# A change to a kernel

A Trainium2 kernel in raw Bass. Each change is traced through the code before it is run; then its result is given, and at the end why.

## The inputs

From the reference program:

~~~python
D_MODEL = 1024
BATCH = 1
SEQ = 512
DEPTH = 1
CHUNK = 64
Q_BLOCK = 128
MLA_HEADS = 8
MLA_NOPE = 64
MLA_ROPE = 32
MLA_V = 64
MLA_Q_RANK = 384
MLA_KV_RANK = 256
ROPE_THETA = 10000.0
RWKV_HEADS = 8
RWKV_HEAD = 64
RWKV_WIDTH = RWKV_HEADS * RWKV_HEAD
DECAY_RANK = 64
AAA_RANK = 64
GATE_RANK = 128
GN_EPS = 64e-5
N_GROUPS = 4
EXPERTS_PER_GROUP = 8
N_EXPERTS = N_GROUPS * EXPERTS_PER_GROUP
TOP_K_IN_GROUP = 2
EXPERT_FF = 256
RMS_EPS = 1e-6
N_BRANCHES = 2
NEG_INF = -1e30
MLA_IN = MLA_Q_RANK + MLA_KV_RANK + MLA_ROPE
RWKV_IN = 3 * RWKV_WIDTH + DECAY_RANK + AAA_RANK + GATE_RANK
GATE_IN = N_BRANCHES * D_MODEL
IN_WIDTH = MLA_IN + RWKV_IN + GATE_IN
IN_SPLITS = (MLA_Q_RANK, MLA_Q_RANK + MLA_KV_RANK, MLA_IN, MLA_IN + RWKV_IN)
RWKV_SPLITS = (RWKV_WIDTH, 2 * RWKV_WIDTH, 3 * RWKV_WIDTH, 3 * RWKV_WIDTH + DECAY_RANK, 3 * RWKV_WIDTH + DECAY_RANK + AAA_RANK)
kernel_name = 'hybrid_mla_rwkv7_hmoe_block'
~~~

The reference program's inputs, by name, type and shape:

~~~text
x: float32 [1, 512, 1024]
c: float32 [1, 1024]
positions: int32 [1, 512]
w_ada: float32 [1, 1024, 6144]
b_ada: float32 [1, 6144]
g_pre_mix: float32 [1, 1024]
g_post_mix: float32 [1, 1024]
g_pre_ffn: float32 [1, 1024]
g_post_ffn: float32 [1, 1024]
w_in: float32 [1, 1024, 4512]
g_cq: float32 [1, 384]
w_uq: float32 [1, 384, 768]
g_ckv: float32 [1, 256]
w_ukv: float32 [1, 256, 1024]
w_o_mla: float32 [1, 512, 1024]
mu_shift: float32 [1, 1792]
w_decay_up: float32 [1, 64, 512]
decay_bias: float32 [1, 512]
w_a_up: float32 [1, 64, 512]
a_bias: float32 [1, 512]
w_g_up: float32 [1, 128, 512]
k_k: float32 [1, 512]
k_a: float32 [1, 512]
r_k: float32 [1, 8, 64]
lnx_w: float32 [1, 512]
lnx_b: float32 [1, 512]
w_o_rwkv: float32 [1, 512, 1024]
w_out: float32 [1, 1024, 1024]
w_router_group: float32 [1, 1024, 4]
b_router_group: float32 [1, 4]
w_router_expert: float32 [1, 1024, 32]
b_router_expert: float32 [1, 32]
w_exp_gate: float32 [1, 32, 1024, 256]
w_exp_up: float32 [1, 32, 1024, 256]
w_exp_down: float32 [1, 32, 256, 1024]
~~~

## The kernel

This version passes the check below. Parts that the changes do not touch are left out, as marked.

~~~python
import math
from contextlib import ExitStack
import numpy as np
import concourse.bass as bass
from concourse import mybir
F32 = mybir.dt.float32
I32 = mybir.dt.int32
ALU = mybir.AluOpType
ACT = mybir.ActivationFunctionType
AX = mybir.AxisListType
P = 128
S = 512
D = 1024
NT = S // P
ND = D // P
HEADS = 8
NOPE, ROPE, VD = 64, 32, 64
QR, KVR = 384, 256
RW = 512
NJ = RW // P
ZR = 3 * RW + 64 + 64 + 128
NZ = ZR // P
C_CKV, C_KR, C_ZR = QR, QR + KVR, QR + KVR + ROPE
C_GATE = C_ZR + ZR
NE, NG, EG, FF = 32, 4, 8, 256
ATT_SCALE = 1.0 / math.sqrt(NOPE + ROPE)
RMS_EPS, GN_EPS = 1e-6, 64e-5
DECAY = -math.exp(-0.5)
CH = 128
NC = S // CH
LEVELS = 7
NEG = -1e30
ROPE_THETA = 10000.0
ROUND = 1.5 * 2.0 ** 23
TWO_PI = 2 * math.pi
ROWS = {}
# ... lines 37 to 42 left out
NROWS = _at
def two_pi_parts():
    def short(x, bits):
        m, e = math.frexp(x)
        return math.ldexp(round(m * 2 ** bits) / 2 ** bits, e)
    a = short(TWO_PI, 11)
    b = short(TWO_PI - a, 11)
    return a, b, float(np.float32(TWO_PI - a - b))
def job_list():
    jobs = ["par", "ada0", "ada1", "ada2", "ada3"]
    jobs += [f"xT{j}" for j in range(ND)]
    jobs += ["cq0", "cq1", "cq2", "cqss", "ckv0", "ckv1", "ckvss", "kr", "krs"]
    jobs += ["ada4"]
    jobs += [f"z{j}" for j in range(0, 4)] + ["ada5"]
    jobs += [f"z{j}" for j in range(4, 8)] + ["ada6"]
    jobs += [f"z{j}" for j in range(8, 12)] + ["ada7"]
    jobs += ["z12", "z13"]
    for t in range(2):
        jobs += [f"qr{t}", f"qs{t}"]
    jobs += [f"qn{j}" for j in range(4)] + [f"kn{j}" for j in range(4)] + [f"v{i}" for i in range(NT)]
    jobs += [f"ada{c}" for c in range(8, 12)]
    units = [(h, q) for h in range(HEADS) for q in range(NT)]
    for u in range(len(units) + 2):
        if u < len(units):
            jobs.append("s%d_%d" % units[u])
        if u >= 2:
            h, q = units[u - 2]
            jobs.append(f"t{h}_{q}")
            if q == NT - 1:
                jobs.append(f"o{h}")
    jobs += [f"uw{j}" for j in range(NJ)] + [f"ua{j}" for j in range(NJ)] + [f"ug{j}" for j in range(NJ)]
    jobs += [f"kss{j}" for j in range(NJ)] + [f"bon{j}" for j in range(NJ)]
    for c in range(NC):
        for g in range(2):
            jobs += [f"mr{c}_{g}_{b}" for b in range(2)]
            jobs += [f"nr{c}_{g}_{b}" for b in range(2)]
        jobs += [f"tok{c}_{n}" for n in range(3)]
        jobs += [f"x{c}_{g}" for g in range(2)]
        for l in range(1, LEVELS):
            jobs += [f"p{c}_{l}_{g}" for g in range(2)]
            if l < LEVELS - 1:
                jobs += [f"dx{c}_{l}_{g}" for g in range(2)]
            jobs += [f"dt{c}_{l}_{g}" for g in range(2)]
        jobs += [f"rhs{c}_{g}" for g in range(2)] + [f"sa{c}"] + [f"y{c}_{g}" for g in range(2)]
        if c < NC - 1:
            jobs += [f"st{c}"]
    jobs += [f"gm{j}" for j in range(NJ)] + [f"gv{j}" for j in range(NJ)]
    for hf in range(2):
        for k in ("ga", "gb", "om", "or"):
            jobs += [f"{k}{hf}_{j}" for j in range(4)]
    jobs += [f"yo{i}_{n}" for i in range(NT) for n in range(2)]
    jobs += [f"hT{j}" for j in range(ND)]
    jobs += [f"lg{i}" for i in range(NT)]
    return jobs
def layer(nc, I, out):
    JOBS = {n: i for i, n in enumerate(job_list())}
    TP1, TP2, TP3 = two_pi_parts()
    with ExitStack() as ctx:
        arena = ctx.enter_context(nc.sbuf_tensor("arena", [P, 206 * 256], F32))
        ps = ctx.enter_context(nc.psum_tensor("ps", [P, 8, 512], F32))
        def at(kb, *shape):
            n = 1
            for s in shape:
                n *= s
            v = arena[:, int(kb * 256):int(kb * 256) + n]
            if len(shape) == 1:
                return v
            names = [chr(97 + i) for i in range(len(shape))]
            return v.rearrange(f"p ({' '.join(names)}) -> p {' '.join(names)}", **dict(zip(names, shape)))
        sems = {}
        def sem(name):
            if name not in sems:
                sems[name] = ctx.enter_context(nc.semaphore(name))
            return sems[name]
        psum_full = [sem(f"psum_full{b}") for b in range(8)]
        psum_free = [sem(f"psum_free{b}") for b in range(8)]
        SLOT, NSLOT = 16, 3
        HT = at(48, ND, S)
        X = at(64, NT, D)
        SQ = at(64, 5, S)
        Q, K, V = at(64, HEADS, S), at(80, HEADS, S), at(96, NT, RW)
        CQ, CKV, KR, KRS = at(104, 3, S), at(110, 2, S), at(114, S), at(116, S)
        OT = at(118, NJ, S)
        ZS = at(126, NZ, S)
        RAW = at(154, 4, S + 1)
        PROWS = at(104, P)
        IDXP, IDXF, IDXX = (at(k, P).bitcast(I32) for k in (104.5, 105, 105.5))
        POSI = at(106, S).bitcast(I32)
        ACC = at(163, 2, S)
        TR = at(167, 5, S)
        SWK = at(180, 8, 32)
        COS, SIN = at(181, S), at(183, S)
        PR, PT = at(163, 3, S), at(169, 2, NT, S)
        AR = at(64, NJ, NC, 2, CH)
        CUM = KT = at(80, NJ, S)
        RESET = BT = at(88, NJ, S)
        G, SW, AA = at(96, NJ, S), at(104, NJ, S), at(154, NJ, S)
        T1, KK = at(163, NJ, S), at(171, NJ, S)
        RZ, KZ, VZ = ZS[:, 0:4], ZS[:, 4:8], ZS[:, 8:12]
        XI, XT, SA = at(104, HEADS, CH), at(108, HEADS, CH), at(112, HEADS, VD)
        BTOK, KTOK, VTOK, ST = at(114, RW), at(116, RW), at(150, RW), at(152, NJ, VD)
        TOK = [BTOK, KTOK, VTOK]
        MOFF = at(154, 2, HEADS, CH)
        MR, NR = at(163, HEADS, 2 * CH), at(171, HEADS, 2 * CH)
        P1, RHS = at(179, HEADS, CH), at(183, HEADS, VD)
        BONUS, YT = RZ, KZ
        GA, GB, MIX = at(163, 4, S), at(171, 4, S), at(80, ND, S)
        XN2, YACC, JUNK = at(126, NT, D), at(142, NT, D), at(104, D)
        ACTT, SIL, TUP = at(80, 2, 2, S), at(88, 2, 2, S), at(108, S)
        IDENT, XU, MASKS, MASK2 = at(185, P), at(185.5, P), at(186, LEVELS, P), at(189.5, 2, P)
        BO, BOM, ONES, PAR = at(190.5, P), at(191, P), at(191.5, P), at(192, P)
        GROW = at(192.5, 2, D)
        COLS = at(200.5, 160)
        MODA1, MODB1, MODA2, MODB2 = (COLS[:, 8 * i:8 * i + 8] for i in range(4))
        OMKA, SS2, RS2, SIGN = COLS[:, 32:36], COLS[:, 36:40], COLS[:, 40:44], COLS[:, 44:45]
        SSY, SS4 = COLS[:, 48:56], COLS[:, 56:60]
        SILC, SS, RSTD = COLS[:, 64:72], COLS[:, 72:76], COLS[:, 76:80]
        RSUM, RINV = COLS[:, 96:128], COLS[:, 128:160]
        WR = at(201.25, ND, 36)
        MX, NMX = at(202.5, 32), at(202.75, 32)
        MID, FDEC = at(203, NJ, NC), at(203.25, NJ, NC)
        COMB = at(203.5, NT, NE)
        BR = at(204, 36)
        LOGITS = at(163, NT, 36)
        GHOT, GEXP = at(164, NT, NG), at(164.25, NT, NG)
        EIN, ETMP, HOT1, HOT2 = (at(164.5 + 0.25 * k, NT, EG) for k in range(4))
        GMX, PSEL, EMX1, EMX2, E21, W1, TMX, DUM = (at(165.5 + 0.0625 * k, NT) for k in range(8))
        RANKW, CB = at(166, 8), at(166.25, 2, NT)
        EW = [(at(24 * s, ND, FF), at(24 * s + 8, ND, FF), at(24 * s + 16, 2, D)) for s in range(2)]
        def par(v, j=None):
            a, k = ROWS[v]
            return PAR[:, a:a + k] if j is None else PAR[:, a + j:a + j + 1]
        def wsrc(w, c0, n, k=ND):
            return w[:, c0:c0 + n].rearrange("(k p) n -> p k n", p=P)
        W = {n: I[n][0] for n in ("w_ada", "w_in", "w_uq", "w_ukv", "w_o_mla", "w_o_rwkv", "w_out")}
# ... lines 178 to 187 left out
        for hf in range(2):
# ... lines 189 to 193 left out
        SEQ = {n: i for i, (n, _, _) in enumerate(items)}
        NPARTS = {"uq": 12, "ukv": 4, "ups": 3, "oo0": 2, "oo1": 2}
# ... lines 196 to 204 left out
        def wbuf(name, *shape):
            return at(SLOT * (SEQ[name] % NSLOT), *shape)
        def wait_weights(eng, name):
            i = SEQ[name]
            eng.wait_ge(sem(f"w_landed{i % NSLOT}"), landed[i])
        def full(eng, job):
            n = JOBS[job]
            eng.wait_ge(psum_full[n % 8], n // 8 + 1)
        def bank_of(job):
            return JOBS[job] % 8
        def bank(job):
            return ps[:, JOBS[job] % 8, :]
        block = ctx.enter_context(nc.Block())
        LAST_JOB = {"cq": "cq2", "kv": "krs", "r": "z3", "k": "z7", "vv": "z11", "wag": "z13", "uq": "qn3",
                    "ukv": "v3", "ups": "ug3", "ga0": "ga0_3", "ga1": "ga1_3", "gb0": "gb0_3", "gb1": "gb1_3",
                    "oo0": "or0_3", "oo1": "or1_3", "wo0": "yo3_0", "wo1": "yo3_1"}
        UNITS = [(h, q) for h in range(HEADS) for q in range(NT)]
        BASE = [sum(1 for n in JOBS.values() if n % 8 == b) for b in range(8)]
        N0 = len(JOBS)
        def MOE_SEQ(n):
            return sum(1 for m in range(N0, n) if m % 8 == n % 8)
        def drained(eng, job):
            n = JOBS[job]
            eng.wait_ge(psum_free[n % 8], n // 8 + 1)
        def flat(name):
            v = I[name]
            return v.rearrange("a h c -> a (h c)") if len(v.shape) == 3 else v
        @block.sync
        def _(sp):
            for name, (a, k) in ROWS.items():
                sp.dma_start(PROWS[a:a + k, :], flat(name).rearrange("a (k p) -> (a k) p", p=P)).then_inc(sem("rows_landed"), 16)
            sp.dma_start(POSI, I["positions"].partition_broadcast(P).rearrange("p a s -> p (a s)")).then_inc(sem("pos_landed"), 16)
            sp.dma_start(X, I["x"][0].rearrange("(i p) d -> p i d", p=P)).then_inc(sem("x_landed"), 16)
            for i, (name, who, src) in enumerate(items):
# ... lines 239 to 270 left out
                if name == "ada3":
                    sp.dma_start(GROW[:, 0, :], I["g_post_mix"].partition_broadcast(P).rearrange("p a s -> p (a s)")).then_inc(sem("grow_landed"), 16)
                    sp.dma_start(GROW[:, 1, :], I["g_post_ffn"].partition_broadcast(P).rearrange("p a s -> p (a s)")).then_inc(sem("grow_landed"), 16)
                    sp.dma_start(WR[:, :, 0:NG], wsrc(I["w_router_group"][0], 0, NG)).then_inc(sem("wr_landed"), 16)
                    sp.dma_start(WR[:, :, NG:], wsrc(I["w_router_expert"][0], 0, NE)).then_inc(sem("wr_landed"), 16)
                    sp.dma_start(BR[0:1, 0:NG], I["b_router_group"]).then_inc(sem("wr_landed"), 16)
                    sp.dma_start(BR[0:1, NG:], I["b_router_expert"]).then_inc(sem("wr_landed"), 16)
            full(sp, f"y{NC - 1}_1")
            sp.dma_start(X, I["x"][0].rearrange("(i p) d -> p i d", p=P)).then_inc(sem("x_landed"), 16)
            full(sp, "yo3_1")
            with sp.Fori(0, NE // 2) as i:
                for s in range(2):
                    last = N0 + 12 * s + 11
                    sp.wait_ge(psum_full[last % 8], BASE[last % 8] + 3 * i + MOE_SEQ(last) - 2)
                    e = i * 2 + s
                    ew = sem(f"expert_landed{s}")
                    sp.dma_start(EW[s][0], I["w_exp_gate"][0, bass.ds(e, 1)].rearrange("a (k p) n -> p (a k) n", p=P)).then_inc(ew, 16)
                    sp.dma_start(EW[s][1], I["w_exp_up"][0, bass.ds(e, 1)].rearrange("a (k p) n -> p (a k) n", p=P)).then_inc(ew, 16)
                    sp.dma_start(EW[s][2], I["w_exp_down"][0, bass.ds(e, 1)].rearrange("a (k p) n -> p (a k) n", p=P)).then_inc(ew, 16)
            for i in range(NT):
                sp.wait_ge(sem("out_ready"), i + 1)
                sp.dma_start(out[0, i * P:(i + 1) * P, :], X[:, i, :]).then_inc(sem("out_stored"), 16)
            sp.wait_ge(sem("out_stored"), 16 * NT)
        @block.gpsimd
        def _(pool):
            step = [0]
            def link(ins):
                step[0] += 1
                ins.then_inc(sem("pool_step"), 1)
                pool.wait_ge(sem("pool_step"), step[0])
            nc.gpsimd.iota(IDXP, [[0, P]], base=0, channel_multiplier=1).then_inc(sem("iota"), 1)
            pool.wait_ge(sem("iota"), 1)
            nc.gpsimd.iota(IDXF, [[1, P]], base=0, channel_multiplier=0).then_inc(sem("iota"), 1)
            pool.wait_ge(sem("iota"), 2)
            nc.gpsimd.memset(ONES, 1.0).then_inc(sem("ones"), 1)
            pool.wait_ge(sem("ones"), 1)
            link(nc.gpsimd.memset(RAW[:, :, 0:1], 0.0))
            wait_weights(pool, "kv")
            kv = wbuf("kv", ND, 288)
            link(nc.gpsimd.tensor_copy(SWK[:, :, 0:16], kv[:, :, 272:288]))
            nc.gpsimd.tensor_copy(SWK[:, :, 16:32], kv[:, :, 256:272]).then_inc(sem("swk"), 1)
            pool.wait_ge(sem("swk"), 1)
            full(pool, "z0")
            link(nc.gpsimd.memset(Q[96:100], 1.0))
            link(nc.gpsimd.affine_select(out=Q[96:100], in_=Q[96:100], compare_op=ALU.is_ge, fill=0.0, base=0,
                                        pattern=[[0, HEADS], [1, S]], channel_multiplier=-P))
            link(nc.gpsimd.affine_select(out=Q[96:100], in_=Q[96:100], compare_op=ALU.is_ge, fill=0.0, base=63,
                                        pattern=[[0, HEADS], [-1, S]], channel_multiplier=P))
            link(nc.gpsimd.memset(K[96:100], NEG))
            link(nc.gpsimd.affine_select(out=K[96:100], in_=K[96:100], compare_op=ALU.is_ge, fill=0.0, base=-64,
                                        pattern=[[0, HEADS], [1, S]], channel_multiplier=-P))
            nc.gpsimd.affine_select(out=K[96:100], in_=K[96:100], compare_op=ALU.is_ge, fill=0.0, base=127, pattern=[[0, HEADS], [-1, S]], channel_multiplier=P).then_inc(sem("chunk_mask"), 1)
            pool.wait_ge(sem("chunk_mask"), 1)
            pool.wait_ge(sem("k_rope0"), 1)
            nc.gpsimd.tensor_copy(K[64:96, 1:HEADS, :], K[64:96, 0:1, :].to_broadcast([32, HEADS - 1, S])).then_inc(sem("k_rope"), 1)
            pool.wait_ge(sem("k_rope"), 1)
            for c in range(NC):
                if c > 0:
                    full(pool, f"sa{c - 1}")
                for g in range(2):
                    drained(pool, f"mr{c}_{g}_0")
                    drained(pool, f"mr{c}_{g}_1")
                    mt = MR[:, 4 * g:4 * g + 4, 0:CH]
                    xt = XT[:, 4 * g:4 * g + 4, :]
                    link(nc.gpsimd.tensor_tensor(xt, mt, MASKS[:, 0:1, :].to_broadcast([P, 4, CH]), ALU.mult))
                    nc.gpsimd.tensor_tensor(xt, xt, IDENT.unsqueeze(1).to_broadcast([P, 4, CH]), ALU.add).then_inc(sem("xt_start"), 1)
                    pool.wait_ge(sem("xt_start"), 2 * c + g + 1)
                for l in range(1, LEVELS):
                    for g in range(2):
                        if l > 2:
                            full(pool, f"p{c}_{l - 2}_{g}")
                        nc.gpsimd.tensor_tensor(MOFF[:, l % 2, 4 * g:4 * g + 4, :], MR[:, 4 * g:4 * g + 4, 0:CH], MASKS[:, l:l + 1, :].to_broadcast([P, 4, CH]), ALU.mult).then_inc(sem("moff"), 1)
                        pool.wait_ge(sem("moff"), 2 * ((LEVELS - 1) * c + l - 1) + g + 1)
        @block.tensor
        def _(pe):
            T = nc.tensor
            state = {"n": 0}
            def fill(job):
                n = JOBS[job]
                assert n == state["n"], (job, n, state["n"])
                state["n"] += 1
                if n >= 8:
                    pe.wait_ge(psum_free[n % 8], n // 8)
                return ps[:, n % 8, :]
            def project(job, lhs, rhs, n_k, o=None):
                b = fill(job)
                o = b if o is None else o(b)
                for k in range(n_k):
                    mm = T.matmul(o, lhs(k), rhs(k), start=(k == 0), stop=(k == n_k - 1))
                mm.then_inc(psum_full[bank_of(job)], 1)
# ... lines 361 to 374 left out
            pe.wait_ge(sem("rows_landed"), 16 * len(ROWS))
# ... lines 376 to 502 left out
                def stage(job, g, lhs, rhs):
                    b = fill(job)
                    for j in range(4):
                        mm = T.matmul(b[:, j * P:(j + 1) * P], lhs[:, 4 * g + j, :], rhs[:, 4 * g + j, :], start=True, stop=True)
                    mm.then_inc(psum_full[bank_of(job)], 1)
                for l in range(1, LEVELS):
                    for g in range(2):
                        pe.wait_ge(sem("moff"), 2 * ((LEVELS - 1) * c + l - 1) + g + 1)
# ... lines 511 to 597 left out
            pe.wait_ge(sem("xn2"), 4)
# ... lines 599 to 606 left out
            for i in range(NT):
# ... lines 608 to 610 left out
                mm = T.matmul(b[:, 0:36], ONES[0:1, :], BR[0:1, :], start=False, stop=True)
                mm.then_inc(psum_full[bank_of(f"lg{i}")], 1)
            with pe.Fori(0, NE // 2) as it:
                for s in range(2):
                    pe.wait_ge(sem(f"expert_landed{s}"), 48 * it + 48)
                    for m in range(12):
                        n = N0 + 12 * s + m
                        pe.wait_ge(psum_free[n % 8], BASE[n % 8] + 3 * it + MOE_SEQ(n))
                        b = ps[:, n % 8, :]
                        if m < 4:
                            w, t = EW[s][m // 2], m % 2
                            for k in range(ND):
                                mm = T.matmul(b, w[:, k, t * P:(t + 1) * P], HT[:, k, :], start=(k == 0), stop=(k == ND - 1))
                        else:
                            i, hf = (m - 4) // 2, (m - 4) % 2
                            if m == 4:
                                pe.wait_ge(sem("act_ready"), 4 * it + 2 * s + 2)
                            for k in range(2):
                                mm = T.matmul(b, ACTT[:, s, k, i * P:(i + 1) * P], EW[s][2][:, k, hf * 512:(hf + 1) * 512],
                                              start=(k == 0), stop=(k == 1))
                        mm.then_inc(psum_full[n % 8], 1)
        @block.scalar
        def _(act):
            step = [0]
            def link(ins):
                step[0] += 1
                ins.then_inc(sem("act_step"), 1)
                act.wait_ge(sem("act_step"), step[0])
            A = nc.scalar.activation
# ... lines 640 to 812 left out
            act.wait_ge(sem("emax"), 1)
            A(E21, E21, ACT.Exp).then_inc(sem("eexp"), 1)
            act.wait_ge(sem("eexp"), 1)
            with act.Fori(0, NE // 2) as it:
                for s in range(2):
                    for m in range(2):
                        n = N0 + 12 * s + m
                        act.wait_ge(psum_full[n % 8], BASE[n % 8] + 3 * it + MOE_SEQ(n) + 1)
                        A(SIL[:, s, m, :], ps[:, n % 8, :], ACT.Silu).then_inc(psum_free[n % 8], 1)
            act.wait_ge(sem("y_fin"), 1)
            for i in range(NT):
                link(A(JUNK, YACC[:, i, :], ACT.Square, accum_out=SS[:, i:i + 1]))
            nc.scalar.copy(SS, SS).then_inc(sem("fin_ss"), 1)
            act.wait_ge(sem("fin_ss"), 1)
            act.wait_ge(sem("fin_var"), 1)
            A(SS, SS, ACT.Sqrt).then_inc(sem("fin_sqrt"), 1)
            act.wait_ge(sem("fin_sqrt"), 1)
        @block.vector
        def _(dve):
            step = [0]
            def link(ins):
                step[0] += 1
                ins.then_inc(sem("dve_step"), 1)
                dve.wait_ge(sem("dve_step"), step[0])
            v = nc.vector
            dve.wait_ge(sem("iota"), 2)
# ... lines 839 to 957 left out
            def shift(j):
                drained(dve, f"z{j}")
                raw = RAW[:, j % 4, :]
                link(v.tensor_tensor(ZS[:, j, :], raw[:, 0:S], raw[:, 1:], ALU.subtract))
                v.scalar_tensor_tensor(ZS[:, j, :], ZS[:, j, :], par("mu_shift", j), raw[:, 1:], ALU.mult, ALU.add).then_inc(sem("zs"), 1)
                dve.wait_ge(sem("zs"), j + 1)
# ... lines 964 to 1161 left out
                v.tensor_scalar(XN2[:, i, :], X[:, i, :], RS2[:, i:i + 1], None, ALU.mult).then_inc(sem("xn2"), 1)
                dve.wait_ge(sem("xn2"), i + 1)
# ... lines 1164 to 1203 left out
            link(v.tensor_tensor(HOT1, HOT1, W1.unsqueeze(2).to_broadcast([P, NT, EG]), ALU.mult))
            link(v.tensor_tensor(HOT2, HOT2, E21.unsqueeze(2).to_broadcast([P, NT, EG]), ALU.mult))
            link(v.tensor_tensor(HOT1, HOT1, HOT2, ALU.add))
            for g in range(NG):
                link(v.tensor_tensor(COMB[:, :, g * EG:(g + 1) * EG], HOT1, GHOT[:, :, g:g + 1].to_broadcast([P, NT, EG]), ALU.mult))
            link(v.memset(YACC, 0.0))
            with dve.Fori(0, NE // 2) as it:
                for s in range(2):
                    cb = CB[:, s]
                    v.tensor_copy(cb, COMB[:, :, bass.ds(it * 2 + s, 1)].rearrange("p i o -> p (i o)")).then_inc(sem("comb_step"), 1)
                    for m in range(2, 12):
                        n = N0 + 12 * s + m
                        dve.wait_ge(psum_full[n % 8], BASE[n % 8] + 3 * it + MOE_SEQ(n) + 1)
                        b = ps[:, n % 8, :]
                        if m < 4:
                            g = n - 2
                            dve.wait_ge(psum_free[g % 8], BASE[g % 8] + 3 * it + MOE_SEQ(g) + 1)
                            v.tensor_tensor(ACTT[:, s, m - 2, :], b, SIL[:, s, m - 2, :], ALU.mult).then_inc(sem("act_ready"), 1)
                            dve.wait_ge(sem("act_ready"), 4 * it + 2 * s + m - 1)
                            v.tensor_copy(DUM, DUM).then_inc(psum_free[n % 8], 1)
                        else:
                            i, hf = (m - 4) // 2, (m - 4) % 2
                            y = YACC[:, i, hf * 512:(hf + 1) * 512]
                            if m == 4:
                                dve.wait_ge(sem("comb_step"), 2 * it + s + 1)
                            v.scalar_tensor_tensor(y, b, cb[:, i:i + 1], y, ALU.mult, ALU.add).then_inc(psum_free[n % 8], 1)
            v.tensor_copy(DUM, DUM).then_inc(sem("y_fin"), 1)
            dve.wait_ge(sem("y_fin"), 1)
            dve.wait_ge(sem("fin_ss"), 1)
            v.tensor_scalar(SS, SS, 1.0 / D, RMS_EPS, ALU.mult, ALU.add).then_inc(sem("fin_var"), 1)
            dve.wait_ge(sem("fin_var"), 1)
            dve.wait_ge(sem("fin_sqrt"), 1)
            link(v.reciprocal(SS, SS))
            for i in range(NT):
                link(v.scalar_tensor_tensor(YACC[:, i, :], YACC[:, i, :], SS[:, i:i + 1], GROW[:, 1, :], ALU.mult, ALU.mult))
                v.tensor_tensor(X[:, i, :], X[:, i, :], YACC[:, i, :], ALU.add).then_inc(sem("out_ready"), 1)
                dve.wait_ge(sem("out_ready"), i + 1)
_INS = ['x', 'c', 'positions', 'w_ada', 'b_ada', 'g_pre_mix', 'g_post_mix', 'g_pre_ffn', 'g_post_ffn',
        'w_in', 'g_cq', 'w_uq', 'g_ckv', 'w_ukv', 'w_o_mla', 'mu_shift', 'w_decay_up', 'decay_bias',
# ... lines 1243 to 1245 left out
def kernel(**inputs):
# ... lines 1247 to 1252 left out
    for name in _INS:
        a = _np.ascontiguousarray(inputs[name])
        arrays[f"in_{name}"] = a
        aps[name] = nc.dram_tensor(f"in_{name}", a.shape, _mybir.dt.from_np(a.dtype), kind="ExternalInput").ap()
    freq = _np.tile((ROPE_THETA ** (-_np.arange(0, ROPE, 2) / ROPE)).astype(_np.float32), 128 // (ROPE // 2))[None, :]
    arrays["rope_inv_freq"] = freq
    aps["inv_freq"] = nc.dram_tensor("rope_inv_freq", freq.shape, _mybir.dt.float32, kind="ExternalInput").ap()
    out = nc.dram_tensor("out_0", (1, S, D), _mybir.dt.float32, kind="ExternalOutput").ap()
# ... lines 1261 to 1264 left out
~~~

## The check

Each version is built for the chip and then run in the instruction-level simulator with its race detector on. The run must end, and the outputs must be finite and agree with the reference within bounds. A version can fail by a data race, a semaphore race, a deadlock, NaN or inf, wrong values, a read of memory that it has not written, or a refusal by the build. The simulator fills memory that was never written with NaN and refuses most reads of bytes that still belong to an earlier tile. The race detector takes semaphore waits and drains, with what follows from them, as order. Queue order serves between TensorE's matmuls and transposes, except in the row-tile case below; on another engine it does not order a compute instruction's write after an earlier compute instruction's read, whatever the distance. It also counts as data races, when nothing orders them, two engines on one PSUM bank and 32-partition quadrant, reads included; two matmuls from different row tiles of one tiling mode into one bank and quadrant; and two Pool instructions in which different Q7 cores both read or both write the same 16 partitions, the cores being counted from each operand's start partition. A wait on an engine's compute instruction covers its earlier compute instructions. Most reads of SBUF or PSUM bytes last written under another tensor's name are refused, padding included.

## Change 1, to the kernel above

~~~diff
--- before.py
+++ after.py
@@ -5,6 +5,7 @@
 from concourse import mybir
 F32 = mybir.dt.float32
 I32 = mybir.dt.int32
+U32 = mybir.dt.uint32
 ALU = mybir.AluOpType
 ACT = mybir.ActivationFunctionType
 AX = mybir.AxisListType
@@ -29,6 +30,10 @@
 CH = 128
 NC = S // CH
 LEVELS = 7
+CAP = 128
+XBLK = (2 * S - 1) // CAP
+NBLK = NE + XBLK
+FAR = 1 << 20
 NEG = -1e30
 ROPE_THETA = 10000.0
 ROUND = 1.5 * 2.0 ** 23
@@ -92,13 +97,16 @@
             jobs += [f"{k}{hf}_{j}" for j in range(4)]
     jobs += [f"yo{i}_{n}" for i in range(NT) for n in range(2)]
     jobs += [f"hT{j}" for j in range(ND)]
-    jobs += [f"lg{i}" for i in range(NT)]
+    jobs += [f"lg{i}" for i in range(NT)] + ["rank"]
     return jobs
 def layer(nc, I, out):
     JOBS = {n: i for i, n in enumerate(job_list())}
     TP1, TP2, TP3 = two_pi_parts()
     with ExitStack() as ctx:
         arena = ctx.enter_context(nc.sbuf_tensor("arena", [P, 206 * 256], F32))
+        XD = nc.dram_tensor("normed_tokens", [S, D], F32).ap()
+        YD = nc.dram_tensor("expert_rows", [2 * S, D], F32).ap()
+        TABD = nc.dram_tensor("block_table", [P * NBLK, 4], I32).ap()
         ps = ctx.enter_context(nc.psum_tensor("ps", [P, 8, 512], F32))
         def at(kb, *shape):
             n = 1
@@ -147,8 +155,13 @@
         P1, RHS = at(179, HEADS, CH), at(183, HEADS, VD)
         BONUS, YT = RZ, KZ
         GA, GB, MIX = at(163, 4, S), at(171, 4, S), at(80, ND, S)
-        XN2, YACC, JUNK = at(126, NT, D), at(142, NT, D), at(104, D)
-        ACTT, SIL, TUP = at(80, 2, 2, S), at(88, 2, 2, S), at(108, S)
+        XN2, YS, JUNK = at(126, NT, D), at(126, NT, D), at(104, D)
+        TUP = at(108, S)
+        XG, HG, YB = at(48, 3, D), at(104, 3, ND, P), at(142, 3, D)
+        SIL, ACTB, ACTT = at(154, 3, FF), at(157, 3, FF), at(160, 3, 2, P)
+        EW = [(at(k, ND, 2, FF), at(k + 16, 2, D)) for k in (0, 24, 80)]
+        GU_BANK = (2, 3, 7)
+        YL = at(0, NT, 2, D)
         IDENT, XU, MASKS, MASK2 = at(185, P), at(185.5, P), at(186, LEVELS, P), at(189.5, 2, P)
         BO, BOM, ONES, PAR = at(190.5, P), at(191, P), at(191.5, P), at(192, P)
         GROW = at(192.5, 2, D)
@@ -167,8 +180,19 @@
         GHOT, GEXP = at(164, NT, NG), at(164.25, NT, NG)
         EIN, ETMP, HOT1, HOT2 = (at(164.5 + 0.25 * k, NT, EG) for k in range(4))
         GMX, PSEL, EMX1, EMX2, E21, W1, TMX, DUM = (at(165.5 + 0.0625 * k, NT) for k in range(8))
-        RANKW, CB = at(166, 8), at(166.25, 2, NT)
-        EW = [(at(24 * s, ND, FF), at(24 * s + 8, ND, FF), at(24 * s + 16, 2, D)) for s in range(2)]
+        RANKW = at(166, 8)
+        SEL = at(170, 3, NT, NE)
+        RANK, CNT = at(171.5, NT, NE), at(172, NE)
+        EXTRA, INCL, EIDX, STMP = at(172.25, NE), at(172.5, NE), at(172.75, NE), at(173, NT, NE)
+        RK, EK, XK, QK, QT = (at(173.5 + 0.03125 * k, NT) for k in range(5))
+        OVT, OVS, BIDX = at(174, XBLK, NE), at(182, XBLK), at(182.25, XBLK)
+        OVE, OVN = at(182.5, XBLK).bitcast(I32), at(182.75, 1).bitcast(I32)
+        TOK4, EIDI, BIDI = at(183, NT).bitcast(I32), at(183.25, NE).bitcast(I32), at(183.5, XBLK).bitcast(I32)
+        REC = at(184, 2, NT, 4).bitcast(I32)
+        ROWI = at(184.25, 2, NT).bitcast(I32)
+        GI, SR = at(184.375, 3, 4).bitcast(I32), at(184.5, 3, 4).bitcast(I32)
+        TAB = at(166.25, NBLK, 4).bitcast(I32)
+        DEFT = at(179, NBLK, 4).bitcast(I32)
         def par(v, j=None):
             a, k = ROWS[v]
             return PAR[:, a:a + k] if j is None else PAR[:, a + j:a + j + 1]
@@ -220,9 +244,6 @@
                     "oo0": "or0_3", "oo1": "or1_3", "wo0": "yo3_0", "wo1": "yo3_1"}
         UNITS = [(h, q) for h in range(HEADS) for q in range(NT)]
         BASE = [sum(1 for n in JOBS.values() if n % 8 == b) for b in range(8)]
-        N0 = len(JOBS)
-        def MOE_SEQ(n):
-            return sum(1 for m in range(N0, n) if m % 8 == n % 8)
         def drained(eng, job):
             n = JOBS[job]
             eng.wait_ge(psum_free[n % 8], n // 8 + 1)
@@ -277,16 +298,39 @@
                     sp.dma_start(BR[0:1, NG:], I["b_router_expert"]).then_inc(sem("wr_landed"), 16)
             full(sp, f"y{NC - 1}_1")
             sp.dma_start(X, I["x"][0].rearrange("(i p) d -> p i d", p=P)).then_inc(sem("x_landed"), 16)
+            def load_expert(e, s, landed_sem):
+                g, d = EW[s]
+                for n, w in enumerate(("w_exp_gate", "w_exp_up")):
+                    sp.dma_start(g[:, :, n, :], I[w][0, bass.ds(e, 1)].rearrange("a (k p) n -> p (a k) n", p=P)).then_inc(sem(landed_sem), 16)
+                sp.dma_start(d, I["w_exp_down"][0, bass.ds(e, 1)].rearrange("a (k p) n -> p (a k) n", p=P)).then_inc(sem(landed_sem), 16)
             full(sp, "yo3_1")
-            with sp.Fori(0, NE // 2) as i:
-                for s in range(2):
-                    last = N0 + 12 * s + 11
-                    sp.wait_ge(psum_full[last % 8], BASE[last % 8] + 3 * i + MOE_SEQ(last) - 2)
-                    e = i * 2 + s
-                    ew = sem(f"expert_landed{s}")
-                    sp.dma_start(EW[s][0], I["w_exp_gate"][0, bass.ds(e, 1)].rearrange("a (k p) n -> p (a k) n", p=P)).then_inc(ew, 16)
-                    sp.dma_start(EW[s][1], I["w_exp_up"][0, bass.ds(e, 1)].rearrange("a (k p) n -> p (a k) n", p=P)).then_inc(ew, 16)
-                    sp.dma_start(EW[s][2], I["w_exp_down"][0, bass.ds(e, 1)].rearrange("a (k p) n -> p (a k) n", p=P)).then_inc(ew, 16)
+            for b in range(3):
+                load_expert(b, b, f"expert_landed{b}")
+            sp.wait_ge(sem("table_default"), 1)
+            sp.dma_start(TABD.rearrange("(p b) c -> p b c", p=P), DEFT).then_inc(sem("table_cleared"), 16)
+            for i in range(NT):
+                sp.wait_ge(sem("xn2"), i + 1)
+                sp.dma_start(XD[i * P:(i + 1) * P, :], XN2[:, i, :]).then_inc(sem("xn_stored"), 16)
+            sp.wait_ge(sem("table_filled"), 16 * 2 * NT)
+            sp.dma_start(TAB, TABD.rearrange("(p b) c -> p b c", p=P)).then_inc(sem("table_landed"), 16)
+            with sp.Fori(0, 9) as i:
+                for j in range(3):
+                    b = i * 3 + 3 + j
+                    sp.wait_ge(sem("dn_full"), b * 2 - 4)
+                    load_expert(b, j, f"expert_landed{j}")
+            for b in (30, 31):
+                sp.wait_ge(sem("dn_full"), 2 * b - 4)
+                load_expert(b, b % 3, f"expert_landed{b % 3}")
+            sp.wait_ge(sem("overflow_known"), 1)
+            more = sp.value_load(OVN[0:1, 0:1], min_val=0, max_val=XBLK)
+            with sp.If(more > 0):
+                with sp.Fori(0, XBLK) as i:
+                    sp.wait_ge(sem("dn_full"), i * 2 + 2 * NE)
+                    e = sp.value_load(OVE[0:1, bass.ds(i, 1)], min_val=0, max_val=NE - 1)
+                    load_expert(e, 0, "more_expert_landed")
+            sp.wait_ge(sem("rows_stored"), 1)
+            for i in range(NT):
+                sp.dma_start(YL[:, i, :, :], YD[2 * P * i:2 * P * (i + 1), :].rearrange("(p c) d -> p c d", c=2)).then_inc(sem(f"rows_landed{i}"), 16)
             for i in range(NT):
                 sp.wait_ge(sem("out_ready"), i + 1)
                 sp.dma_start(out[0, i * P:(i + 1) * P, :], X[:, i, :]).then_inc(sem("out_stored"), 16)
@@ -341,6 +385,67 @@
                             full(pool, f"p{c}_{l - 2}_{g}")
                         nc.gpsimd.tensor_tensor(MOFF[:, l % 2, 4 * g:4 * g + 4, :], MR[:, 4 * g:4 * g + 4, 0:CH], MASKS[:, l:l + 1, :].to_broadcast([P, 4, CH]), ALU.mult).then_inc(sem("moff"), 1)
                         pool.wait_ge(sem("moff"), 2 * ((LEVELS - 1) * c + l - 1) + g + 1)
+            nc.gpsimd.iota(TOK4, [[P, NT]], base=0, channel_multiplier=1).then_inc(sem("route_iota"), 1)
+            nc.gpsimd.iota(EIDI, [[1, NE]], base=0, channel_multiplier=0).then_inc(sem("route_iota"), 1)
+            nc.gpsimd.iota(BIDI, [[1, XBLK]], base=0, channel_multiplier=0).then_inc(sem("route_iota"), 1)
+            full(pool, "hT0")
+            nc.gpsimd.iota(DEFT, [[4, NBLK], [1, 4]], base=FAR, channel_multiplier=4 * NBLK).then_inc(sem("table_default"), 1)
+            for i in range(NT):
+                full(pool, f"lg{i}")
+            link(nc.gpsimd.memset(XG, 0.0))
+            pool.wait_ge(sem("records"), 1)
+            pool.wait_ge(sem("table_cleared"), 16)
+            for k in range(2):
+                for i in range(NT):
+                    nc.gpsimd.indirect_dma_start(TABD, bass.IndirectOffsetOnAxis(ap=ROWI[:, k, i:i + 1].bitcast(U32), axis=0),
+                                                 REC[:, k, i, :], None).then_inc(sem("table_filled"), 16)
+            pool.wait_ge(sem("table_landed"), 16)
+            pool.wait_ge(sem("xn_stored"), 16 * NT)
+            def gather(b, s, landed_sem):
+                link_to(nc.gpsimd.tensor_copy(GI[:, s, :], TAB[:, b, :]), "gi", b)
+                nc.gpsimd.indirect_dma_start(XG[:, s, :], None, XD, bass.IndirectOffsetOnAxis(ap=GI[:, s, 0:1].bitcast(U32), axis=0),
+                                             bounds_check=S - 1, oob_is_err=False).then_inc(sem(landed_sem), 16)
+            def record(b, s):
+                link_to(nc.gpsimd.tensor_copy(SR[:, s, :], TAB[:, b, :]), "sr_ready", b)
+            def link_to(ins, name, b):
+                ins.then_inc(sem(name), 1)
+                pool.wait_ge(sem(name), b + 1)
+            def scatter(b, s, stored_sem):
+                for n in range(2):
+                    pool.wait_ge(sem(f"dn_free{n}"), b + 1)
+                nc.gpsimd.indirect_dma_start(YD, bass.IndirectOffsetOnAxis(ap=SR[:, s, 1:2].bitcast(U32), axis=0), YB[:, s, :], None,
+                                             bounds_check=2 * S - 1, oob_is_err=False).then_inc(sem(stored_sem), 16)
+            for b in range(3):
+                gather(b, b, f"xg_landed{b}")
+            record(0, 0)
+            for b in (1, 2):
+                pool.wait_ge(sem("xp_full"), 2 * b)
+                gather(b + 2, (b + 2) % 3, f"xg_landed{(b + 2) % 3}")
+                record(b, b)
+                scatter(b - 1, b - 1, f"yb_stored{b - 1}")
+            for b in range(3, 30):
+                pool.wait_ge(sem("xp_full"), 2 * b)
+                gather(b + 2, (b + 2) % 3, f"xg_landed{(b + 2) % 3}")
+                pool.wait_ge(sem(f"yb_stored{b % 3}"), 16 * (b // 3))
+                record(b, b % 3)
+                scatter(b - 1, (b - 1) % 3, f"yb_stored{(b - 1) % 3}")
+            for b in (30, 31):
+                pool.wait_ge(sem(f"yb_stored{b % 3}"), 160)
+                record(b, b % 3)
+                scatter(b - 1, (b - 1) % 3, f"yb_stored{(b - 1) % 3}")
+            scatter(31, 1, "yb_stored1")
+            for s, n in enumerate((11, 11, 10)):
+                pool.wait_ge(sem(f"yb_stored{s}"), 16 * n)
+            more = pool.value_load(OVN[0:1, 0:1], min_val=0, max_val=XBLK)
+            with pool.If(more > 0):
+                for i in range(XBLK):
+                    b = NE + i
+                    pool.wait_ge(sem("xp_full"), 2 * b)
+                    gather(b, 0, "more_landed")
+                    record(b, 0)
+                    scatter(b, 0, "more_stored")
+                    pool.wait_ge(sem("more_stored"), 16 * i + 16)
+            nc.gpsimd.tensor_copy(GI[:, 0, 3:4], GI[:, 0, 2:3]).then_inc(sem("rows_stored"), 1)
         @block.tensor
         def _(pe):
             T = nc.tensor
@@ -610,25 +715,86 @@
                     T.matmul(b[:, 0:36], HT[:, k, i * P:(i + 1) * P], WR[:, k, :], start=(k == 0), stop=False)
                 mm = T.matmul(b[:, 0:36], ONES[0:1, :], BR[0:1, :], start=False, stop=True)
                 mm.then_inc(psum_full[bank_of(f"lg{i}")], 1)
-            with pe.Fori(0, NE // 2) as it:
-                for s in range(2):
-                    pe.wait_ge(sem(f"expert_landed{s}"), 48 * it + 48)
-                    for m in range(12):
-                        n = N0 + 12 * s + m
-                        pe.wait_ge(psum_free[n % 8], BASE[n % 8] + 3 * it + MOE_SEQ(n))
-                        b = ps[:, n % 8, :]
-                        if m < 4:
-                            w, t = EW[s][m // 2], m % 2
-                            for k in range(ND):
-                                mm = T.matmul(b, w[:, k, t * P:(t + 1) * P], HT[:, k, :], start=(k == 0), stop=(k == ND - 1))
-                        else:
-                            i, hf = (m - 4) // 2, (m - 4) % 2
-                            if m == 4:
-                                pe.wait_ge(sem("act_ready"), 4 * it + 2 * s + 2)
-                            for k in range(2):
-                                mm = T.matmul(b, ACTT[:, s, k, i * P:(i + 1) * P], EW[s][2][:, k, hf * 512:(hf + 1) * 512],
-                                              start=(k == 0), stop=(k == 1))
-                        mm.then_inc(psum_full[n % 8], 1)
+            b = fill("rank")
+            pe.wait_ge(sem("sel"), 1)
+            for i in range(NT):
+                for m in range(i + 1):
+                    T.matmul(b[:, i * NE:(i + 1) * NE], ONES if m < i else MASK2[:, 0, :], SEL[:, 2, m, :], start=(m == 0), stop=(m == i))
+            for m in range(NT):
+                mm = T.matmul(b[:, NT * NE:(NT + 1) * NE], ONES, SEL[:, 2, m, :], start=(m == 0), stop=(m == NT - 1))
+            mm.then_inc(psum_full[bank_of("rank")], 1)
+            for n in range(8):
+                pe.wait_ge(psum_free[n], BASE[n])
+            def xp(b, s, first=False):
+                for n in range(2):
+                    if not first:
+                        pe.wait_ge(sem("xp_free"), b * 2 + n - 1)
+                    for k in range(4):
+                        mm = T.transpose(ps[:, n, k * P:(k + 1) * P], XG[:, s, (4 * n + k) * P:(4 * n + k + 1) * P], IDENT)
+                    mm.then_inc(sem("xp_full"), 1)
+            def gu(b, s):
+                pe.wait_ge(sem("xp_free"), b * 2 + 2)
+                for k in range(ND):
+                    mm = T.matmul(ps[:, GU_BANK[s], :], HG[:, s, k, :], EW[s][0][:, k].rearrange("p a n -> p (a n)"),
+                                  start=(k == 0), stop=(k == ND - 1))
+                mm.then_inc(sem("gu_full"), 1)
+            def at_(b, s):
+                pe.wait_ge(sem("act_ready"), b + 1)
+                for k in range(2):
+                    mm = T.transpose(ps[:, 4, k * P:(k + 1) * P], ACTB[:, s, k * P:(k + 1) * P], IDENT)
+                mm.then_inc(sem("at_full"), 1)
+            def dn(b, s, first=False):
+                pe.wait_ge(sem("at_free"), b + 1)
+                for n in range(2):
+                    if not first:
+                        pe.wait_ge(sem(f"dn_free{n}"), b)
+                    for k in range(2):
+                        mm = T.matmul(ps[:, 5 + n, :], ACTT[:, s, k, :], EW[s][1][:, k, n * 512:(n + 1) * 512],
+                                      start=(k == 0), stop=(k == 1))
+                    mm.then_inc(sem("dn_full"), 1)
+            pe.wait_ge(sem("xg_landed0"), 16)
+            xp(0, 0, True)
+            pe.wait_ge(sem("expert_landed0"), 48)
+            gu(0, 0)
+            pe.wait_ge(sem("xg_landed1"), 16)
+            xp(1, 1)
+            pe.wait_ge(sem("expert_landed1"), 48)
+            gu(1, 1)
+            at_(0, 0)
+            pe.wait_ge(sem("xg_landed2"), 16)
+            xp(2, 2)
+            dn(0, 0, True)
+            with pe.Fori(0, 9) as i:
+                for j in range(3):
+                    b, s = i * 3 + 2 + j, (2 + j) % 3
+                    pe.wait_ge(sem(f"expert_landed{s}"), (i + (2 + j) // 3) * 48 + 48)
+                    gu(b, s)
+                    at_(b - 1, (s + 2) % 3)
+                    pe.wait_ge(sem(f"xg_landed{j}"), i * 16 + 32)
+                    xp(b + 1, j)
+                    dn(b - 1, (s + 2) % 3)
+            for b in (29, 30, 31):
+                s = b % 3
+                pe.wait_ge(sem(f"expert_landed{s}"), 48 * (b // 3 + 1))
+                gu(b, s)
+                at_(b - 1, (b - 1) % 3)
+                if b < 31:
+                    pe.wait_ge(sem(f"xg_landed{(b + 1) % 3}"), 16 * ((b + 1) // 3 + 1))
+                    xp(b + 1, (b + 1) % 3)
+                dn(b - 1, (b - 1) % 3)
+            at_(31, 1)
+            dn(31, 1)
+            pe.wait_ge(sem("overflow_known"), 1)
+            more = pe.value_load(OVN[0:1, 0:1], min_val=0, max_val=XBLK)
+            with pe.If(more > 0):
+                with pe.Fori(0, XBLK) as i:
+                    b = i + NE
+                    pe.wait_ge(sem("more_landed"), i * 16 + 16)
+                    xp(b, 0)
+                    pe.wait_ge(sem("more_expert_landed"), i * 48 + 48)
+                    gu(b, 0)
+                    at_(b, 0)
+                    dn(b, 0)
         @block.scalar
         def _(act):
             step = [0]
@@ -813,20 +979,47 @@
             act.wait_ge(sem("emax"), 1)
             A(E21, E21, ACT.Exp).then_inc(sem("eexp"), 1)
             act.wait_ge(sem("eexp"), 1)
-            with act.Fori(0, NE // 2) as it:
-                for s in range(2):
-                    for m in range(2):
-                        n = N0 + 12 * s + m
-                        act.wait_ge(psum_full[n % 8], BASE[n % 8] + 3 * it + MOE_SEQ(n) + 1)
-                        A(SIL[:, s, m, :], ps[:, n % 8, :], ACT.Silu).then_inc(psum_free[n % 8], 1)
-            act.wait_ge(sem("y_fin"), 1)
-            for i in range(NT):
-                link(A(JUNK, YACC[:, i, :], ACT.Square, accum_out=SS[:, i:i + 1]))
+            def silu(b, s):
+                act.wait_ge(sem("gu_full"), b + 1)
+                A(SIL[:, s, :], ps[:, GU_BANK[s], 0:FF], ACT.Silu).then_inc(sem("sil_ready"), 1)
+            def take_x(b, s):
+                for n in range(2):
+                    act.wait_ge(sem("xp_full"), b * 2 + n + 1)
+                    for k in range(4 * n, 4 * n + 4):
+                        ins = A(HG[:, s, k, :], ps[:, n, (k % 4) * P:(k % 4 + 1) * P], ACT.Identity, bias=MODB2[:, k:k + 1],
+                                scale=MODA2[:, k:k + 1])
+                    ins.then_inc(sem("xp_free"), 1)
+            def take_y(b, s):
+                act.wait_ge(sem("dn_full"), b * 2 + 2)
+                act.wait_ge(sem("sr_ready"), b + 1)
+                A(YB[:, s, 512:], ps[:, 6, :], ACT.Copy, scale=SR[:, s, 2:3].bitcast(F32)).then_inc(sem("dn_free1"), 1)
+            take_x(0, 0)
+            silu(0, 0)
+            take_x(1, 1)
+            with act.Fori(0, 10) as i:
+                for j in range(3):
+                    b, s = i * 3 + 1 + j, (1 + j) % 3
+                    silu(b, s)
+                    take_x(b + 1, (s + 1) % 3)
+                    take_y(b - 1, j)
+            silu(31, 1)
+            take_y(30, 0)
+            take_y(31, 1)
+            act.wait_ge(sem("overflow_known"), 1)
+            more = act.value_load(OVN[0:1, 0:1], min_val=0, max_val=XBLK)
+            with act.If(more > 0):
+                with act.Fori(0, XBLK) as i:
+                    b = i + NE
+                    take_x(b, 0)
+                    silu(b, 0)
+                    take_y(b, 0)
+            for i in range(NT):
+                act.wait_ge(sem("y_fin"), i + 1)
+                link(A(JUNK, YS[:, i, :], ACT.Square, accum_out=SS[:, i:i + 1]))
             nc.scalar.copy(SS, SS).then_inc(sem("fin_ss"), 1)
             act.wait_ge(sem("fin_ss"), 1)
             act.wait_ge(sem("fin_var"), 1)
             A(SS, SS, ACT.Sqrt).then_inc(sem("fin_sqrt"), 1)
-            act.wait_ge(sem("fin_sqrt"), 1)
         @block.vector
         def _(dve):
             step = [0]
@@ -1201,42 +1394,92 @@
             link(v.reciprocal(W1, W1))
             link(v.tensor_tensor(W1, W1, PSEL, ALU.mult))
             link(v.tensor_tensor(E21, E21, W1, ALU.mult))
-            link(v.tensor_tensor(HOT1, HOT1, W1.unsqueeze(2).to_broadcast([P, NT, EG]), ALU.mult))
-            link(v.tensor_tensor(HOT2, HOT2, E21.unsqueeze(2).to_broadcast([P, NT, EG]), ALU.mult))
-            link(v.tensor_tensor(HOT1, HOT1, HOT2, ALU.add))
-            for g in range(NG):
-                link(v.tensor_tensor(COMB[:, :, g * EG:(g + 1) * EG], HOT1, GHOT[:, :, g:g + 1].to_broadcast([P, NT, EG]), ALU.mult))
-            link(v.memset(YACC, 0.0))
-            with dve.Fori(0, NE // 2) as it:
-                for s in range(2):
-                    cb = CB[:, s]
-                    v.tensor_copy(cb, COMB[:, :, bass.ds(it * 2 + s, 1)].rearrange("p i o -> p (i o)")).then_inc(sem("comb_step"), 1)
-                    for m in range(2, 12):
-                        n = N0 + 12 * s + m
-                        dve.wait_ge(psum_full[n % 8], BASE[n % 8] + 3 * it + MOE_SEQ(n) + 1)
-                        b = ps[:, n % 8, :]
-                        if m < 4:
-                            g = n - 2
-                            dve.wait_ge(psum_free[g % 8], BASE[g % 8] + 3 * it + MOE_SEQ(g) + 1)
-                            v.tensor_tensor(ACTT[:, s, m - 2, :], b, SIL[:, s, m - 2, :], ALU.mult).then_inc(sem("act_ready"), 1)
-                            dve.wait_ge(sem("act_ready"), 4 * it + 2 * s + m - 1)
-                            v.tensor_copy(DUM, DUM).then_inc(psum_free[n % 8], 1)
-                        else:
-                            i, hf = (m - 4) // 2, (m - 4) % 2
-                            y = YACC[:, i, hf * 512:(hf + 1) * 512]
-                            if m == 4:
-                                dve.wait_ge(sem("comb_step"), 2 * it + s + 1)
-                            v.scalar_tensor_tensor(y, b, cb[:, i:i + 1], y, ALU.mult, ALU.add).then_inc(psum_free[n % 8], 1)
-            v.tensor_copy(DUM, DUM).then_inc(sem("y_fin"), 1)
-            dve.wait_ge(sem("y_fin"), 1)
+            dve.wait_ge(sem("route_iota"), 3)
+            link(v.tensor_copy(EIDX, EIDI))
+            link(v.tensor_copy(BIDX, BIDI))
+            for k, hot in enumerate((HOT1, HOT2)):
+                for g in range(NG):
+                    link(v.tensor_tensor(SEL[:, k, :, g * EG:(g + 1) * EG], hot, GHOT[:, :, g:g + 1].to_broadcast([P, NT, EG]), ALU.mult))
+            v.tensor_tensor(SEL[:, 2], SEL[:, 0], SEL[:, 1], ALU.add).then_inc(sem("sel"), 1)
+            full(dve, "rank")
+            link(v.tensor_copy(RANK.rearrange("p i e -> p (i e)"), bank("rank")[:, 0:NT * NE]))
+            v.tensor_copy(CNT, bank("rank")[:, NT * NE:(NT + 1) * NE]).then_inc(psum_free[bank_of("rank")], 1)
+            drained(dve, "rank")
+            def steps(out_, x, tmp, most):
+                link(v.tensor_scalar(out_, x, CAP - 0.5, None, ALU.is_gt))
+                for m in range(2, most // CAP + 1):
+                    link(v.tensor_scalar(tmp, x, m * CAP - 0.5, None, ALU.is_gt))
+                    link(v.tensor_tensor(out_, out_, tmp, ALU.add))
+            link(v.tensor_scalar(CNT, CNT, 1.0, None, ALU.subtract))
+            steps(EXTRA, CNT, STMP[:, 0, :], S - 1)
+            link(v.tensor_scalar(STMP[:, 0, :], EXTRA, 0.0, 1.0, ALU.mult, ALU.add))
+            link(v.tensor_tensor_scan(INCL, STMP[:, 0, :], EXTRA, 0.0, ALU.mult, ALU.add))
+            link(v.tensor_tensor(EXTRA, INCL, EXTRA, ALU.subtract))
+            link(v.tensor_tensor(OVT, INCL.unsqueeze(1).to_broadcast([P, XBLK, NE]), BIDX.unsqueeze(2).to_broadcast([P, XBLK, NE]), ALU.is_le))
+            link(v.tensor_reduce(OVS, OVT, AX.X, ALU.add))
+            link(v.tensor_scalar(OVS, OVS, NE - 1.0, None, ALU.min))
+            link(v.tensor_copy(OVE, OVS))
+            v.tensor_copy(OVN, INCL[:, NE - 1:NE]).then_inc(sem("overflow_known"), 1)
+            link(v.memset(REC, 0))
+            for k, w in enumerate((W1, E21)):
+                for src, dst in ((RANK, RK), (EIDX.unsqueeze(1).to_broadcast([P, NT, NE]), EK),
+                                 (EXTRA.unsqueeze(1).to_broadcast([P, NT, NE]), XK)):
+                    link(v.tensor_tensor(STMP, SEL[:, k], src, ALU.mult))
+                    link(v.tensor_reduce(dst, STMP, AX.X, ALU.add))
+                steps(QK, RK, QT, S - 1)
+                link(v.scalar_tensor_tensor(RK, QK, -float(CAP), RK, ALU.mult, ALU.add))
+                link(v.tensor_scalar(XK, XK, NE - 1.0, None, ALU.add))
+                link(v.tensor_tensor(XK, XK, QK, ALU.add))
+                link(v.tensor_tensor(XK, XK, EK, ALU.subtract))
+                link(v.tensor_scalar(QK, QK, 1.0, None, ALU.min))
+                link(v.tensor_tensor(XK, XK, QK, ALU.mult))
+                link(v.tensor_tensor(XK, XK, EK, ALU.add))
+                link(v.scalar_tensor_tensor(RK, RK, float(NBLK), XK, ALU.mult, ALU.add))
+                link(v.tensor_copy(ROWI[:, k, :], RK))
+                link(v.tensor_copy(REC[:, k, :, 0], TOK4))
+                link(v.tensor_scalar(REC[:, k, :, 1], TOK4, 2.0, float(k), ALU.mult, ALU.add))
+                link(v.tensor_copy(REC[:, k, :, 2].bitcast(F32), w))
+            v.tensor_copy(DUM, XK).then_inc(sem("records"), 1)
+            def act_mul(b, s):
+                dve.wait_ge(sem("sil_ready"), b + 1)
+                v.tensor_tensor(ACTB[:, s, :], ps[:, GU_BANK[s], FF:], SIL[:, s, :], ALU.mult).then_inc(sem("act_ready"), 1)
+            def take_act(b, s):
+                dve.wait_ge(sem("at_full"), b + 1)
+                v.tensor_copy(ACTT[:, s].rearrange("p k t -> p (k t)"), ps[:, 4, 0:2 * P]).then_inc(sem("at_free"), 1)
+            def take_y(b, s):
+                dve.wait_ge(sem("dn_full"), b * 2 + 1)
+                dve.wait_ge(sem("sr_ready"), b + 1)
+                v.tensor_scalar(YB[:, s, 0:512], ps[:, 5, :], SR[:, s, 2:3].bitcast(F32), None, ALU.mult).then_inc(sem("dn_free0"), 1)
+            act_mul(0, 0)
+            with dve.Fori(0, 10) as i:
+                for j in range(3):
+                    b, s = i * 3 + 1 + j, (1 + j) % 3
+                    take_act(b - 1, j)
+                    act_mul(b, s)
+                    take_y(b - 1, j)
+            take_act(30, 0)
+            act_mul(31, 1)
+            take_y(30, 0)
+            take_act(31, 1)
+            take_y(31, 1)
+            more = dve.value_load(OVN[0:1, 0:1], min_val=0, max_val=XBLK)
+            with dve.If(more > 0):
+                with dve.Fori(0, XBLK) as i:
+                    b = i + NE
+                    act_mul(b, 0)
+                    take_act(b, 0)
+                    take_y(b, 0)
+            for i in range(NT):
+                dve.wait_ge(sem(f"rows_landed{i}"), 16)
+                v.tensor_tensor(YS[:, i, :], YL[:, i, 0, :], YL[:, i, 1, :], ALU.add).then_inc(sem("y_fin"), 1)
             dve.wait_ge(sem("fin_ss"), 1)
             v.tensor_scalar(SS, SS, 1.0 / D, RMS_EPS, ALU.mult, ALU.add).then_inc(sem("fin_var"), 1)
             dve.wait_ge(sem("fin_var"), 1)
             dve.wait_ge(sem("fin_sqrt"), 1)
             link(v.reciprocal(SS, SS))
             for i in range(NT):
-                link(v.scalar_tensor_tensor(YACC[:, i, :], YACC[:, i, :], SS[:, i:i + 1], GROW[:, 1, :], ALU.mult, ALU.mult))
-                v.tensor_tensor(X[:, i, :], X[:, i, :], YACC[:, i, :], ALU.add).then_inc(sem("out_ready"), 1)
+                link(v.scalar_tensor_tensor(YS[:, i, :], YS[:, i, :], SS[:, i:i + 1], GROW[:, 1, :], ALU.mult, ALU.mult))
+                v.tensor_tensor(X[:, i, :], X[:, i, :], YS[:, i, :], ALU.add).then_inc(sem("out_ready"), 1)
                 dve.wait_ge(sem("out_ready"), i + 1)
 _INS = ['x', 'c', 'positions', 'w_ada', 'b_ada', 'g_pre_mix', 'g_post_mix', 'g_pre_ffn', 'g_post_ffn',
         'w_in', 'g_cq', 'w_uq', 'g_ckv', 'w_ukv', 'w_o_mla', 'mu_shift', 'w_decay_up', 'decay_bias',
~~~

### Trace

1. The diff, hunk by hunk.
 - Constants: `U32`, `CAP = 128`, `XBLK = 1023 // 128 = 7`, `NBLK = 39`, `FAR`. `job_list` gains `"rank"`.
 - DRAM scratch `XD`, `YD`, `TABD`.
 - Layout: `XG` 48-60 KiB, `HG` 104-116, `YB` 142-154, `SIL`/`ACTB`/`ACTT` 154-163, `EW` at 0, 24 and 80, `YL` 0-32, `YS` on `XN2`. Routing tiles lie at 166-174, 182-184.6 and `DEFT` at 179.
 - `MOE_SEQ` and `N0` go.
 - SP: three expert slots, table clear and load, `XD` store, overflow loop, `YL` load.
 - Pool: four iotas, `XG` memset, table scatter, per-block gather, record and scatter.
 - PE: `rank`, then `xp`, `gu`, `at_`, `dn` on banks 0-1, {2, 3, 7}, 4, 5-6.
 - ACT and DVE: matching drains. DVE also gains the routing arithmetic, and the tail adds two rows per token.

2. PE banks. `for n in range(8): pe.wait_ge(psum_free[n], BASE[n])` drains all earlier jobs, `rank` included. For `xp(b)`, half 0 waits `xp_free` 2b-1, which is half 0 of block b-1. At b=1 that is 1, at b=16 it is 31, at b=31 it is 61. Half 1 waits 2b. Both match the two increments per block in `take_x`.

3. Can `gu(b)` overwrite a bank still being read by block b-3? It waits `xp_free` 2b+2, which follows ACT's `silu(b-3)`. `at_(b-2)`, earlier on PE, waited `act_ready` b-1, which covers `act_mul(b-3)`. ACT and DVE do not read one bank together, because `act_mul` waits `sil_ready` b+1. The Trainium skill's PSUM page calls such overlapping reads collisions, and this wait separates them.

4. Bank 4: `at_(b)` follows `dn(b-1)` on PE, which waited `at_free` b. Banks 5 and 6: `dn(b)` waits `dn_free0`/`dn_free1` >= b, one increment per block each.

5. Expert slots. `load_expert(3)` waits `dn_full` 2, block 0's second half. The last trip, i=8 j=2, is b=29 with wait 54 = 2*27, i.e. blocks 0-26 done, so slot 2 is free. PE's count for b=28 (i=8, j=2, s=1) is (8+1)*48+48 = 480, ten loads of slot 1 (1, 4, ..., 28). Each slot has its own semaphore, with a full wait before the next load.

6. Pool slots. `gather(b + 2)` reuses the slot of b-1 after `xp_full` 2b, so the gather of b-1 has landed and been read. `record(b)` waits `yb_stored{b%3}` 16*(b//3). At b=3 that is 16; at b=30 it is 160 after blocks 0, 3, ..., 27, ten scatters. The final waits 11, 11, 10 match. `take_y` waits `sr_ready` b+1, so `YB` is not rewritten before its scatter has landed.

7. Table. `TABD` rows are p*39+b, and `RK * NBLK + XK` gives the same. The clear completes before the scatter (`table_cleared` 16), and all eight scatters (128) precede the `TAB` load. Default rows hold at least `FAR`, so the bounds checks 511 and 1023 skip them. `XG` is zeroed first, so skipped rows are finite.

8. New memory against old users. `XG` lies on `HT`; its memset waits `full(pool, "lg3")`, after every printed `lg` read of `HT`. `EW[2]` at 80-104 lies on `MIX`; SP waits `yo3_1`. `YS` lies on `XN2`; the `XD` stores are waited at 64 by Pool, long before `y_fin`.

9. Routing tiles at 183-185. The printed layout has `P1, RHS = at(179, HEADS, CH), at(183, HEADS, VD)`. `RHS` is 8*64 = 512 words, words 46848 to 47359. `TOK4` at 183 is words 46848-46851, `EIDI` at 183.25 is words 46912-46943, and `BIDI` at 183.5 is words 46976-46982. All three lie inside `RHS`.

10. When does Pool write them? The three `route_iota` instructions come directly after the chunk loop, and `full(pool, "hT0")` comes only after them. Is anything before them late enough? Pool's last foreign waits in chunk c=3 are `full(pool, f"p{c}_{l - 2}_{g}")` at l=6, so `p3_4_0` and `p3_4_1`; before those, `drained` on `mr3_*` and `full` on `sa2`. The wait left after `p3_4_1` is on Pool's own `moff`.

11. After its `mr`, `nr`, `tok` and `x` jobs, the job order for a chunk is levels `p`, `dx`, `dt` for l=1..6 (no `dx` at l=6), then `rhs{c}_{g}`, then `sa{c}`, then `y`. So `rhs3_0`, `rhs3_1` and `sa3` come after `p3_4_1` by two levels. The `rhs3` results are drained into `RHS` for `sa3` after Pool has been released to run the iotas. The drain lines themselves are left out, but name, shape [HEADS, VD] and job order fix the use. The wait on `sa2` protects only chunk 2's contents.

12. Could a consumer of the iotas hold chunk 3 back? DVE waits `route_iota` 3 only in the routing code, after `E21`, far behind its recurrence work. That wait orders Pool's write before later DVE reads; it does not order it against the earlier `RHS` write. PE's reads of `RHS` for `sa3` have no edge from or to the iotas either. Pool is a separate engine, and the Trainium skill's architecture page says engines synchronize only through semaphores.

13. Effect: Pool normally reaches the iotas first, since `p3_4_1` precedes levels 5 and 6; the `RHS` write for chunk 3 then also replaces token, expert and block numbers with floats. Routing rows would be garbage, and the table scatter passes no `bounds_check`. That damage comes later than the unordered writes themselves.

14. `DEFT` at 179 lies on `P1`, but follows `full(pool, "hT0")`, beyond the whole recurrence. `REC`, `ROWI`, `GI` and `SR` at 184-184.55 also lie on `RHS`, yet are written in DVE routing or after `records`. Those close; only the first three iotas lack the wait.

15. Operand legality: Pool touches SBUF only, each `take_y` has one PSUM input, and `act_mul` has one PSUM and one SBUF input. No refusal shows in the printed lines.

16. Weighing: the block pipeline's counts agree throughout. The iotas of `TOK4`, `EIDI` and `BIDI` against chunk 3's `RHS` write and read are unordered on every schedule and are met before the corrupted indices are used. The forecast is a data race in SBUF.

Verdict before the run: it fails with a data race (chance of passing: 6 in 100).

### Result

The version failed with a data race.

~~~text
RaceCondition: Single-core race (core 0)
WRITE(arena) without proper synchronization with prior op WRITE(arena) which is Pool instruction #83, but this WRITE is only synchronized with Pool instructions through #82.
Prior Instruction I-503 :  PL Iota wait:S[moff]>=48 out=[dt.int32@arena_set+46848:[[52736, 128], [1, 4]]] pattern=[[128, 4]] base=0 channel_multiplier=1  update:S[route_iota]++1
Current Instruction I-4766 : ACT TensorCopy wait:S[psum_full6]>=45 out=[dt.float32@arena_set+46848:[[52736, 128], [1, 256]]] in=[dt.float32@ps_set+3072:[[4096, 128], [1, 256]]]  update:S[psum_free6]++1
  Fi
~~~

## Trying a fix

Steps 9 to 11 found it. Pool's I-503 is the `TOK4` iota at word 46848, after `moff` 48; ACT's I-4766, on `psum_full6` 45, is job 358, `rhs3_0`, writing `RHS`. The iotas need the wait already guarding `DEFT`, which covers the `RHS` reads too.

~~~diff
--- before.py
+++ after.py
@@ -386,8 +386,8 @@
                         nc.gpsimd.tensor_tensor(MOFF[:, l % 2, 4 * g:4 * g + 4, :], MR[:, 4 * g:4 * g + 4, 0:CH], MASKS[:, l:l + 1, :].to_broadcast([P, 4, CH]), ALU.mult).then_inc(sem("moff"), 1)
                         pool.wait_ge(sem("moff"), 2 * ((LEVELS - 1) * c + l - 1) + g + 1)
+            full(pool, "hT0")
             nc.gpsimd.iota(TOK4, [[P, NT]], base=0, channel_multiplier=1).then_inc(sem("route_iota"), 1)
             nc.gpsimd.iota(EIDI, [[1, NE]], base=0, channel_multiplier=0).then_inc(sem("route_iota"), 1)
             nc.gpsimd.iota(BIDI, [[1, XBLK]], base=0, channel_multiplier=0).then_inc(sem("route_iota"), 1)
-            full(pool, "hT0")
             nc.gpsimd.iota(DEFT, [[4, NBLK], [1, 4]], base=FAR, channel_multiplier=4 * NBLK).then_inc(sem("table_default"), 1)
             for i in range(NT):
~~~

`hT0` follows `sa3` on PE, and `sa3` needs both `rhs3` drains, so its completion orders the old `RHS` writes and reads before all three iotas. `DEFT` stays behind the same wait. No count changes, and `hT0` needs nothing from `route_iota`, so no deadlock arises. The remaining risk is a second fault in the routing or block pipeline that this early stop hid; the printed counts and slots agree, so passing is likelier. Chance of passing: 82 in 100.

The patched version passed the check.

The run confirms that the moved wait closes the race and that the routing and block pipeline behind it meets the check; the patched version was not run on a chip. That `sa3` needs both `rhs3` drains, as the forecast has it, rests on left-out lines. The patch cures the fault. What it gives up is Pool's chance to run three small iotas before `hT0`; a wait on `sa3` would likely do. No other printed place needs mending.

## Why change 1 failed

The deciding rule is the check's: a write needs order from semaphore waits, with what follows from them, after an earlier write of the same bytes by another engine. The Trainium skill's architecture page says the same: engines synchronize only through semaphores. Before the change Pool's work ended with the chunk loop's `MOFF` writes, so no Pool write to `RHS` stood there to be ordered.

A chip could be harmed too: iotas first, and floats replace the token and expert numbers; iotas later, and `RHS` may be damaged before `sa3` reads it. Neither was run on a chip.

The trace in hindsight. The forecast of the trace was right. Steps 9 to 12 decided it and hold: the overlap in words, the weak last wait, and the absence of an edge to `rhs3`. Step 1's span 166-174 for the routing tiles leaves out `OVT`, which lies at 174 to 174.875 KiB, and nothing rests on that. The recounts hold: 480 for PE's load of block 28, 54 for SP's last loop wait, 11, 11 and 10 scatters. Step 11 rested on left-out drain lines and said so; the message settles the write, which is an ACT copy out of PSUM. Step 13's order, Pool first, is the order in the message; its garbage routing rows were not run. The patched version leaves the block pipeline of steps 2 to 8 unchanged, and it passed with it.

To carry over. When a change places new tiles on recycled SBUF bytes, convert each address to words, find the last writer and reader of the old tile, and check that the engine making the first new write waits on something after them; a wait placed one line later does not count.
